# A change to a kernel

A Trainium2 kernel in raw Bass. Each change is traced through the code before it is run; then its result is given, and at the end why.

## The inputs

From the reference program:

~~~python
D_MODEL = 1024
BATCH = 1
SEQ = 512
DEPTH = 1
DEC_BATCH = 1
DEC_SEQ = 32
PAST_LEN = 256
CHUNK = 64
REC_BLOCK = CHUNK // 4
HG_HEADS = 4
HG_DK = 128
HG_DV = 128
GDN_HEADS = 4
GDN_DK = 128
GDN_DV = 128
CONV_W = 4
D_FF = -(-(8 * D_MODEL) // (3 * 256)) * 256
N_MOD = 6
EPS = 1e-6
HG_QK = HG_HEADS * HG_DK
HG_V = HG_HEADS * HG_DV
GDN_QK = GDN_HEADS * GDN_DK
GDN_V = GDN_HEADS * GDN_DV
CONV_CH = 2 * GDN_QK + GDN_V
IN_SIZES = (HG_QK, HG_QK, HG_V, HG_V, GDN_QK, GDN_QK, GDN_V, GDN_HEADS, GDN_HEADS, GDN_V, D_MODEL, D_MODEL)
D_IN = 2 * HG_QK + 2 * HG_V + 2 * GDN_QK + 2 * GDN_V + 2 * GDN_HEADS + 2 * D_MODEL
kernel_name = "hybrid_hgrn2_gdn_streaming_step"
_drawn_inputs = setup_inputs
def setup_inputs(seed: int = 0) -> dict:
    key = jax.random.key(seed)
    ks = jax.random.split(key, 24)
    nrm = lambda k, shape, scale: jax.random.normal(k, shape, jnp.float32) * scale
    dt = jnp.exp(jax.random.uniform(ks[15], (DEPTH, GDN_HEADS), jnp.float32, math.log(1e-3), math.log(1e-1)))
    return {
        "x_prompt": nrm(ks[0], (BATCH, SEQ, D_MODEL), 1.0),
        "x_sample": nrm(ks[1], (DEC_BATCH, DEC_SEQ, D_MODEL), 1.0),
        "state_hgrn": nrm(ks[2], (DEPTH, DEC_BATCH, HG_HEADS, HG_DK, HG_DV), 0.5),
        "state_gdn": nrm(ks[3], (DEPTH, DEC_BATCH, GDN_HEADS, GDN_DK, GDN_DV), 0.1),
        "state_conv": nrm(ks[4], (DEPTH, DEC_BATCH, CONV_W - 1, CONV_CH), 1.0),
        "c_prompt": nrm(ks[5], (BATCH, D_MODEL), 1.0),
        "c_sample": nrm(ks[6], (DEC_BATCH, D_MODEL), 1.0),
        "w_ada": nrm(ks[7], (DEPTH, D_MODEL, N_MOD * D_MODEL), 0.5 * D_MODEL ** -0.5),
        "b_ada": nrm(ks[8], (DEPTH, N_MOD * D_MODEL), 0.02),
        "norm_mix": 1.0 + nrm(ks[9], (DEPTH, D_MODEL), 0.02),
        "w_in": nrm(ks[10], (DEPTH, D_MODEL, D_IN), D_MODEL ** -0.5),
        "hg_lb": nrm(ks[11], (DEPTH, HG_QK), 1.0),
        "hg_norm": 1.0 + nrm(ks[12], (DEPTH, HG_DV), 0.02),
        "conv_w": nrm(ks[13], (DEPTH, CONV_W, CONV_CH), CONV_W ** -0.5),
        "gdn_a_log": jnp.log(jax.random.uniform(ks[14], (DEPTH, GDN_HEADS), jnp.float32, 1.0, 16.0)),
        "gdn_dt_bias": dt + jnp.log(-jnp.expm1(-dt)),
        "gdn_norm": 1.0 + nrm(ks[16], (DEPTH, GDN_DV), 0.02),
        "w_proj_a": nrm(ks[17], (DEPTH, HG_V, D_MODEL), HG_V ** -0.5),
        "w_proj_b": nrm(ks[18], (DEPTH, GDN_V, D_MODEL), GDN_V ** -0.5),
        "w_out": nrm(ks[19], (DEPTH, D_MODEL, D_MODEL), D_MODEL ** -0.5),
        "norm_ffn": 1.0 + nrm(ks[20], (DEPTH, D_MODEL), 0.02),
        "w_up": nrm(ks[21], (DEPTH, D_MODEL, 2 * D_FF), D_MODEL ** -0.5),
        "w_down": nrm(ks[22], (DEPTH, D_FF, D_MODEL), D_FF ** -0.5),
        "final_norm": 1.0 + nrm(ks[23], (D_MODEL,), 0.02),
    }
def setup_inputs(seed=0):
    import zlib
    import numpy as np
    out = dict(_drawn_inputs(seed))
    spreads = {}
    factors = {'state_hgrn': 4.965, 'hg_norm': 8.0, 'gdn_norm': 8.0, 'norm_ffn': 8.0, 'final_norm': 2.903}
    for name, (base, spread) in spreads.items():
        noise = np.random.default_rng([zlib.crc32(name.encode()), seed]).standard_normal(out[name].shape)
        drawn = base * np.exp(spread * noise) if base else spread * noise
        out[name] = jnp.asarray(drawn.astype(out[name].dtype))
    for name, factor in factors.items():
        out[name] = (out[name] * factor).astype(out[name].dtype)
    return out
~~~

## The kernel

This version passes the check below. Parts that the changes do not touch are left out, as marked.

~~~python
from contextlib import ExitStack
import numpy as np
import concourse.bass as bass
from concourse import mybir
F32 = mybir.dt.float32
F32R = mybir.dt.float32r
U32 = mybir.dt.uint32
ALU = mybir.AluOpType
ACT = mybir.ActivationFunctionType
P = 128
D = 1024
KD = D // P
SEQ, DEC = 512, 32
TOK = SEQ + DEC
HALF = TOK // 2
QUARTER = TOK // 4
NH = 4
CONV_W = 4
D_FF = 2816
KF = D_FF // P
QUAD = 32
EPS = 1e-6
RAW = 4
LEVELS = 7
N_CHUNK = SEQ // P
CHUNKS = N_CHUNK + 1
FILLS = [(0, 1), (2, 3), (4,)]
QSCALE = float(P) ** -0.5
EARLY = 4
THIRDS = [range(0, 3), range(3, 6), range(6, KD)]
PACK = 2 * N_CHUNK
LAST_SMALL = 4
STAGES = 4
PLAIN = 4
PART = 10
KP = KD // 2
DOWN_K = (KF - PART) // 2
SUM_BY = {1: "pool", 2: "dve", 4: "dve", 3: "pool"}
SUM_ORDER = (1, 2, 4, 3)
SUM_USED = {1: 2, 2: 3, 4: 4, 3: 5}
READS = (0, 1, 2, 4)
PREPARED = ("g", 1, 2, 4, 3, "d")
FIRST_HI = (1, 2, "g", 4, 3, "d")
FIRST_LO = (1, 2, "g", 4, 3, "d")
T4, B11, NT1, NT2, B22, T3, B21 = range(7)
B12 = 7
NORMED = (B11, B12, B22, B21)
SUMMED = (NT1, NT2, T4)
ROUNDED = (B11, NT1, B22, NT2, T3, B21, T4)
PRODUCTS = (("g", B11), (1, NT1), (2, NT2), (4, B22), (3, T3), ("g", B21), ("d", T4))
SUMS_AT = 3
ADA_TILES = 4 * KD
HK = D // 2
BETWEEN = [
    (('g_x', 0, 0), 1), (('g_y', 0, 2), 1), (('g_y', 0, 4), 4), (('g_y', 0, 6), 2), (('g_u', 0, 0), 3),
    (('g_o', 0, 0), 4), (('g_u', 0, 1), 1), (('split_next', 'hf', (0, 0)), 3), (('g_u', 0, 2), 1), (('g_o', 0, 2), 2),
    (('g_u', 0, 3), 4), (('g_gram', 1, 1), 2), (('g_tok', 1), 2), (('g_x', 1, 0), 4),
    (('split_next', 'hq', (0, 0)), 2), (('g_y', 1, 1), 1), (('g_y', 1, 2), 4), (('split_next', 'hq', (0, 1)), 1),
    (('g_y', 1, 3), 1), (('split_next', 'hf', (1, 0)), 3), (('g_y', 1, 4), 1), (('g_y', 1, 5), 3),
    (('split_next', 'hf', (1, 1)), 1), (('g_y', 1, 6), 2), (('split_next', 'og', 4), 3), (('g_o', 1, 0), 4),
    (('g_u', 1, 1), 2), (('g_o', 1, 1), 1), (('split_next', 'og', 6), 1), (('g_o', 1, 2), 1),
    (('g_u', 1, 3), 3), (('h_diag', 0), 1), (('h_level', 0, 1), 2), (('h_level', 0, 2), 3),
    (('split_next', 'hq', (1, 0)), 2), (('h_level', 0, 6), 4), (('split_next', 'og', 1), 3), (('h_o', 0, 1), 4),
    (('h_o', 0, 2), 1), (('h_o', 0, 3), 1), (('split_next', 'og', 3), 1), (('o_scale', 7), 1),
    (('h_level', 1, 2), 1), (('h_level', 1, 4), 1), (('h_level', 1, 6), 1), (('h_o', 1, 0), 4),
    (('o_scale', 2), 2), (('job', 'gate', ('b', 3)), 1), (('evac', 'pa', 1), 1), (('evac', 'pa', 2), 1),
    (('evac', 'pa', 3), 1), (('job', 'gate', ('a', 5)), 1), (('job', 'gate', ('b', 5)), 2),
    (('split_lo', 'pa', 5), 6), (('evac', 'pb', 5), 1), (('job', 'gate', ('a', 6)), 1),
    (('job', 'gate', ('b', 6)), 1), (('split_lo', 'pa', 6), 4), (('job', 'gate', ('a', 7)), 1),
    (('job', 'gate', ('b', 7)), 1), (('split_lo', 'pa', 7), 5), (('evac', 'pb', 7), 1),
]
O_ORDER = [4, 5, 6, 7, 0, 1, 2, 3]
COL = dict(hq=0, hf=512, hi=1024, hog=1536, gq=2048, gk=2560, gv=3072, gagb=3584, gz=3592,
           gate_a=4104, gate_b=5128)
EXT = CONV_W - 1 + SEQ + CONV_W - 1 + DEC
ROW = TOK + 8
CO = EXT - (CONV_W - 1)
SMP = SEQ + CONV_W - 1
VA = dict(b_ada=0, conv_w=48)
VB = dict(norm_mix=0, norm_ffn=8, final=16, hg=24, gdn=25, c=26, conv_state=42)
NA, NB = 96, 78
def length(c):
    return P if c < N_CHUNK else DEC
class Job:
    def __init__(self, w, nk, src, k0, group, first, last, m=P, cols=None):
        self.w, self.nk, self.src, self.k0, self.group = w, nk, src, k0, group
        self.first, self.last, self.m, self.cols = first, last, m, cols or m
def make_plan(t):
    jobs, groups, plan, quicks = [], [], [], []
    def tile(w, c0, m=P):
        return w[:, c0:c0 + m].rearrange("(k p) m -> p k m", p=P)
    def add(kind, arg, parts):
        g = len(groups)
        for n, part in enumerate(parts):
            plan.append(("job", len(jobs)))
            plan.append(("half", len(jobs)))
            jobs.append(Job(group=g, first=(n == 0), last=(n == len(parts) - 1), **part))
        groups.append((kind, arg, len(jobs) - 1))
        plan.append(("evac", g))
    def proj(kind, arg, c0):
        add(kind, arg, [dict(w=tile(t["w_in"], c0), nk=KD, src="h", k0=0)])
    def do(name, *arg):
        plan.append((name, *arg))
    def gdn_inputs(pair):
        return [lambda name=name, slot=slot, h=h:
                proj("conv", (name, pair, h, slot + h), COL[name] + (2 * pair + h) * P)
                for name, slot in (("gk", 2), ("gq", 0), ("gv", 4)) for h in range(2)]
    def hg_inputs(name, pair):
        return [lambda h=h: proj(name, (pair, h), COL[name] + (2 * pair + h) * P) for h in range(2)]
    def parts_of(*work, fine=False):
        mark = len(plan)
        for w in work:
            w()
        parts, head = [], []
        for s in plan[mark:]:
            if s[0] in ("job", "half"):
                job = jobs[s[1]]
                if fine:
                    for q, ks in enumerate(THIRDS):
                        parts.append([3.0 * len(ks) / KD, head + [s if q == 0 else ("more", s[1], int(s[0] == "half"), q)]])
                        if q == 0 and s[0] == "half":
                            parts[-1][1].append(("split_next", s[1]))
                        head = []
                    continue
                parts.append([3.0 * job.nk / KD, head + [s]])
                head = []
            else:
                parts[-1][1].append(s)
        del plan[mark:]
        return parts
    def braid(a, b):
        out, j = [], 0
        for i, x in enumerate(a):
            out.append(x)
            while j < len(b) and (j + 1) * len(a) <= (i + 1) * len(b):
                out.append(b[j])
                j += 1
        return out + b[j:]
    NEED = dict(g_gram=1.6, g_tok=2.8, g_row=2.4, g_x=1.0, g_y=1.2, g_w=1.0, g_u=1.0, g_o=1.3, h_diag=2.2, h_level=2.5, h_k=2.0,
                h_o=1.3, g_norm=0.6, onorm=0.4)
    def need(step):
        name = step[0]
        if step in (("g_u", 0, N_CHUNK), ("g_bcast", 1)):
            return (0.0, 2.0)[name == "g_bcast"] * NEED["g_u"]
        if name in ("g_u", "g_o", "h_o") and step[2] in (0, N_CHUNK):
            return (0.0, 2.0)[step[2] == N_CHUNK] * NEED[name]
        return NEED.get(name, 0.0)
    def weave(steps, parts):
        whole, cost = sum(need(x) for x in steps), sum(p[0] for p in parts)
        wanted = given = 0.0
        left = list(parts)
        for x in steps:
            plan.append(x)
            wanted += need(x) * cost / whole
            while left and given + left[0][0] / 2 <= wanted:
                c, out = left.pop(0)
                given += c
                plan.extend(out)
        for c, out in left:
            plan.extend(out)
    def duo(*adds):
        mark = len(plan)
        for one in adds:
            one()
        steps = plan[mark:]
        del plan[mark:]
        plan.append(("duo", *[s[1] for s in steps if s[0] == "job"]))
        plan.extend(s for s in steps if s[0] not in ("job", "half"))
    for c in range(3):
        do("x_sq", c)
    do("x_first", 0)
    do("x_sq", 3)
    do("x_first", 1)
    do("x_sq", 4)
    do("vectors")
    do("x_first", 2)
    do("c_cols")
    do("x_first", 3)
    do("x_first", 4)
    GK0, GK1, GQ0, GQ1 = range(4)
    do("split", GK0)
    do("ada_rows", 0)
    do("ada_T", 0)
    do("h1", 0)
    do("ada_rows", 1)
    do("gab", 0)
    do("part", GK0, (0,))
    do("ada_T", 1)
    do("part", GK0, (1,))
    do("split", GK1)
    do("h1", 1)
    do("part", GK1, (0, 1))
    do("gab", 1)
    do("part", GK0, (2, 3))
    do("ada_rows", 2)
    do("part", GK1, (2,))
    do("ada_T", 2)
    do("part", GK1, (3,))
    do("h1", 2)
    do("ada_rows", 3)
    do("gab", 2)
    do("part", GK0, (4,))
    do("ada_T", 3)
    do("part", GK0, (5,))
    do("part", GK1, (4, 5))
    do("h1", 3)
    do("sel")
    do("gab", 3)
    do("part", GK0, (6, 7))
    do("split_hi", GQ0)
    do("part", GK1, (6, 7))
    def gdn_steps(pair, extra):
        s = [("g_gram", pair, 0), ("g_gram", pair, 1), ("g_tok", pair), ("g_row", pair)]
        for lv in range(LEVELS):
            s.append(("g_x", pair, lv))
            if lv:
                s.append(("g_y", pair, lv))
        s.append(("g_w", pair))
        tail = []
        for cs in ((0, 4), (1,), (2,), (3,)):
            spread = [("g_bcast", 1)] if pair == 0 and N_CHUNK in cs else []
            tail += [[("g_u", pair, c) for c in cs] + spread, [("g_o", pair, c) for c in cs]]
        return s + [x for both in braid(tail, extra) for x in both] + [("g_end", pair)]
    def hg_steps(pair):
        s = ([("conv_out",)] if pair == 0 else []) + [("h_diag", pair)]
        s += [("h_level", pair, lv) for lv in range(LEVELS)]
        s.append(("h_k", pair))
        s += [("h_o", pair, c) for c in (0, 4, 1, 2, 3)]
        s.append(("h_end", pair))
        return s
    def norm_steps(heads):
        return [(name, n) for n in heads for name in ("o_sq", "onorm")]
    def around(work, inside, after):
        first, *rest = parts_of(work)
        plan.extend(first[1])
        for x in inside:
            do(*x)
        for p in rest:
            plan.extend(p[1])
        for x in after:
            do(*x)
    gk0, gk1, gq0, gq1, gv0, gv1 = gdn_inputs(0)
    mark = len(plan)
    gk0()
    gk1()
    del plan[mark:]
    do("evac", 0)
    do("split_lo", GQ0)
    do("gab_sum")
    around(gq0, [("split_hi", GQ1), ("taps", 0, 0), ("taps", 0, 1), ("gab_rows",), ("split_lo", GQ1), ("evac", 1),
                 ("g_sp",), ("taps", 1, 0), ("taps", 1, 1), ("g_a",)], [])
    around(gq1, [("g_scan",), ("g_sq", 0, 2), ("g_sq", 0, 3), ("g_norm", 0, 2)], [("g_rows",), ("c_load",)])
    around(gv0, [("g_sq", 0, 0), ("g_norm", 0, 3)], [("g_bcast", 0)])
    around(gv1, [("g_sq", 0, 1), ("g_norm", 0, 0), ("g_rel", 0)], [])
    gk0, gk1, gq0, gq1, gv0, gv1 = gdn_inputs(1)
    around(gk0, [("g_norm", 0, 1)], [])
    ahead = [[("g_sq", 1, 2)], [("g_sq", 1, 3)], [("g_norm", 1, 2)], [("g_sq", 1, 0)], [("g_norm", 1, 3)], [],
             [("g_sq", 1, 1)], [("g_norm", 1, 0)], [("g_rel", 1)], [("g_norm", 1, 1)]]
    weave(gdn_steps(0, ahead), parts_of(gk1, gq0, gq1, gv0, gv1, *hg_inputs("hf", 0), fine=True))
    def og(n):
        return lambda: proj("og", n, COL["hog" if n < NH else "gz"] + n % NH * P)
    def hg_rest(pair):
        def second():
            mark = len(plan)
            hq0()
            plan.insert(mark + 1, ("h_v", pair))
        hq0, hq1 = hg_inputs("hq", pair)
        return [*hg_inputs("hi", pair), second, hq1]
    weave(gdn_steps(1, []),
          parts_of(*hg_rest(0), *hg_inputs("hf", 1), *[og(n) for n in range(NH, 2 * NH)], fine=True))
    weave(braid(hg_steps(0), norm_steps(range(NH, 2 * NH))),
          parts_of(*hg_rest(1), *[og(n) for n in range(NH)], fine=True))
    def gate(k, m):
        return lambda: proj("gate", (k, m), COL["gate_" + k] + m * P)
    weave(braid(hg_steps(1), norm_steps(range(2))),
          parts_of(*[gate(k, m) for m in range(EARLY - 1) for k in "ab"], fine=True))
    around(gate("a", EARLY - 1), norm_steps([2])[:1] + norm_steps([3])[:1], norm_steps([2])[1:] + norm_steps([3])[1:])
    for k, m, inside, after in (("b", EARLY - 1, O_ORDER[0:1], O_ORDER[1:3]), ("a", EARLY, O_ORDER[3:4], O_ORDER[4:6]),
                                ("b", EARLY, O_ORDER[6:7], O_ORDER[7:8])):
        around(gate(k, m), [("ogate", n) for n in inside], [])
        if m < EARLY:
            evac = plan.pop()
            plan.extend([("split_hi", len(jobs) + 1), evac, ("split_lo", len(jobs) + 1)])
        for n in after:
            do("ogate", n)
    for m in range(KD):
        if m > EARLY:
            gate("a", m)()
            gate("b", m)()
        at = max(n for n, x in enumerate(plan) if x[0] == "evac")
        plan.insert(at, ("split_hi", len(jobs) + 1))
        do("split_lo", len(jobs) + 1)
        add("pb", m, [dict(w=tile(t["w_pb"], m * P), nk=NH, src="o", k0=NH)])
        add("pa", m, [dict(w=tile(t["w_pa"], m * P), nk=NH, src="o", k0=0)])
        if m == EARLY - 1:
            do("x_load")
    do("gain2")
    for m in range(KD):
        add("out", m, [dict(w=tile(t["w_out"], m * P), nk=KD, src="y", k0=0)])
    plan.insert(len(plan) - 1, ("split", len(jobs) + 1))
    def up(m):
        add("ffg", m, [dict(w=tile(t["w_up"], m * P), nk=KD, src="h2", k0=0)])
        add("ffu", m, [dict(w=tile(t["w_up"], D_FF + m * P), nk=KD, src="h2", k0=0)])
        do("up_mul", m)
    def quick(m):
        u = len(quicks)
        quicks.append((len(jobs), m))
        for c0 in (0, D_FF):
            jobs.append(Job(tile(t["w_up"], c0 + m * P), KD, "x7", 0, None, True, True))
        return u
    def prepare(u):
        return [("q_add", u, 1), ("q_hi", u, 1), ("q_add", u, 2), ("q_lo", u, 1), ("q_hi", u, 2), ("q_add", u, 4)], \
               [("q_hi", u, "g"), ("q_lo", u, 2), ("q_lo", u, "g"), ("q_hi", u, 4), ("q_add", u, 3)], \
               [("q_lo", u, 4), ("q_hi", u, 3), ("q_lo", u, 3), ("q_hi", u, "d"), ("q_lo", u, "d")]
    def quick_run(ms, rest):
        us = [quick(m) for m in ms]
        for u in us:
            nxt = u + 1 if u < us[-1] else None
            for p in range(len(PRODUCTS)):
                do("q_mul", u, p)
            if u == us[1]:
                do("q_read", u, 0)
            if u > us[0]:
                do("q_a", u - 1, 0)
                do("q_hi", u, "d")
                do("q_ahi", u - 1)
                do("q_lo", u, "d")
                do("q_alo", u - 1)
            if u != us[1]:
                do("q_read", u, 0)
            if u == us[0]:
                do("q_read", u, 1)
                plan.extend(rest)
            if nxt is None:
                do("split", len(jobs))
            else:
                do("q_hi", nxt, "g")
                do("q_lo", nxt, "g")
                do("q_add", nxt, 1)
            if u > us[0]:
                do("q_read", u, 1)
            if u == us[1]:
                do("q_read", u, 2)
            if nxt is not None:
                do("q_hi", nxt, 1)
            if u != us[1]:
                do("q_read", u, 2)
            if nxt is not None:
                do("q_add", nxt, 2)
                do("q_lo", nxt, 1)
                do("q_hi", nxt, 2)
            do("q_c12", u)
            if u == us[0]:
                do("q_read", u, 3)
            do("q_silu", u, 1)
            if nxt is not None:
                do("q_add", nxt, 4)
                do("q_hi", nxt, 4)
                do("q_lo", nxt, 2)
            if u > us[0]:
                do("q_read", u, 3)
            do("q_c22", u)
            do("q_a", u, 1)
            if nxt is not None:
                do("q_lo", nxt, 4)
                do("q_add", nxt, 3)
            do("q_c11", u)
            if nxt is not None:
                do("q_hi", nxt, 3)
                do("q_lo", nxt, 3)
            do("q_silu", u, 0)
        do("q_a", us[-1], 0)
        do("q_ahi", us[-1])
        do("q_alo", us[-1])
    def behind_step(step, *steps):
        at = plan.index(step) + 1
        plan[at:at] = steps
    u0 = len(jobs)
    for n in range(2):
        do("first_chunks", u0 + n)
    do("split", u0 + 2)
    do("sums")
    for b in NORMED:
        do("x_norm", b)
    for b in (B11, B12, B22):
        do("x_shift", b)
    mark = len(plan)
    duo(lambda: up(0))
    for m in range(1, PLAIN):
        up(m)
    evac = [s for s in plan[mark:] if s[0] == "evac"]
    rest = {n: [] for n in range(len(evac))}
    sums, high, low = prepare(0)
    rest[0] = [("x_hi", B11)]
    rest[1] = [("x_sum", NT2), ("x_lo", B11), ("up_mul", 0)]
    rest[2] = [("x_hi", NT1), ("x_shift", B21), ("x_sum", T3), ("x_lo", NT1), ("x_hi", B22)]
    rest[3] = [("up_mul", 1), ("x_hi", NT2), ("x_sum", T4), ("x_lo", B22), ("x_hi", T3)]
    rest[4] = [("x_hi", B21), ("x_lo", NT2), ("x_lo", T3), ("x_hi", T4)]
    rest[5] = [sums[0], ("up_mul", 2), sums[1], ("x_lo", B21), *sums[2:]]
    rest[6] = [*high, ("x_lo", T4), low[0]]
    del plan[mark:]
    plan.append(("duo", u0, u0 + 1))
# ... lines 403 to 446 left out
    def behind(at, steps, stops):
        while plan[at][0] not in stops:
            x = plan[at]
            if x[0] == "evac" and "conv" in stops and groups[x[1]][0] == "conv":
                break
            at += 1
            if x[0] in steps or x[0] == "g_x" and "conv" in stops and x[2] == 0:
                break
        return at
    for g, x in enumerate(groups):
        if x[0] == "conv" and g > 1:
            at = plan.index(("evac", g)) + 1
            if x[2] in cut:
                stops = ("conv", "g_sq", "g_tok", "g_gram", "h_diag")
                at = behind(at, ("g_y", "g_u", "g_o"), stops)
                plan.insert(at, ("taps", g, 0))
                plan.insert(behind(at + 1, ("g_y", "g_u", "g_o"), stops), ("taps", g, 1))
                continue
            while plan[at][0] not in ("job", "g_y", "g_u"):
                at += 1
            plan[at + 1:at + 1] = [("taps", g, 0), ("taps", g, 1)]
    plan.insert(plan.index(("gain2",)), ("ada_sum",))
    for n in range(len(plan) - 1, -1, -1):
        if plan[n][0] in ("g_norm", "onorm"):
            stops = ("g_norm", "onorm", "g_rel", "g_gram", "ogate", "h_diag", "duo")
            woven = any(x[0] == "more" for x in plan[n - 12:n])
            at = behind(n + 1, ("g_u", "g_o", "h_level", "h_o"), stops) if woven else n + 1
            plan.insert(at, ("g_scale" if plan[n][0] == "g_norm" else "o_scale", *plan[n][1:]))
    def key(step):
        name = step[0]
        if name == "evac":
            return (name, *groups[step[1]][:2])
        if name in ("job", "half", "more", "split_next", "split", "split_hi", "split_lo"):
            return (name, *groups[jobs[step[1]].group][:2], *step[2:])
        return step
# ... lines 482 to 487 left out
    for before, count in BETWEEN:
# ... lines 489 to 495 left out
def bank_users(step):
    name, a = step[0], step[1:]
    n = len(FILLS)
    return {
        "vectors": ["dve"] * 2, "x_first": ["act", "dve"] if name == "x_first" and a[0] < N_CHUNK else ["act"], "sums": ["act"] * 2, "onorm": ["act"] * 2,
        "ada_rows": ["act"], "ada_T": ["dve", None, None] if name == "ada_T" and a[0] < STAGES - 1 else ["dve"],
        "gab": ["act"] if name == "gab" and a[0] == STAGES - 1 else [], "gab_sum": ["act"] * 2, "g_rows": ["dve"], "g_norm": ["act"] * 2, "g_bcast": ["act"] * n, "g_gram": ["dve"] * n,
        "g_tok": ["act"] * n + ["dve"] * n, "g_row": ["dve"] * n,
        "g_x": ["dve" if name == "g_x" and a[1] == 0 else "act"],
# ... lines 505 to 510 left out
GROUP_USER = dict(conv="act", hi="act", hq="act", hf="act", og="act",
                  gate="act", pa="dve", pb="dve", out="dve", ffg="dve", ffu="dve", down="dve", down_a="dve")
def build(nc, t, outs):
# ... lines 514 to 542 left out
    def nth(at):
        return sum(s[0] == plan[at][0] for s in plan[:at])
# ... lines 545 to 547 left out
    assert all(s[1] == i for i, s in enumerate(s for s in plan if s[0] == "evac"))
    sq_no = {n: sum(x[0] in ("g_sq", "o_sq") for x in plan[:n]) for n in range(len(plan))}
    ctx = ExitStack()
    with ctx:
        def sb(name, shape, dt=F32):
            return ctx.enter_context(nc.sbuf_tensor(name, shape, dt))
        def sem(name):
            return ctx.enter_context(nc.semaphore(name))
# ... lines 556 to 575 left out
        rn = sb("rn", [P, 2, TOK])
        sel = nc.alloc_sbuf_tensor_at("sel", [NH, NH, P], F32, offset=rn_at)
        sq_at = (nc.sbuf_base + 31) // 32 * 32
        sq = sb("sq", [P, 2, TOK])
# ... lines 580 to 587 left out
        def at(phase, name, shape, dt=F32, off=None):
            if off is None:
                off = where[phase]
                where[phase] = off + (int(np.prod(shape[1:])) * 4 + 31) // 32 * 32
                assert where[phase] <= base + room, (phase, name, where[phase] - base, room)
            return nc.alloc_sbuf_tensor_at(name, shape, dt, offset=off)
# ... lines 594 to 610 left out
        S = at("rec", "S", [P, 3, 2, P])
        relT = at("rec", "relT", [P, CHUNKS, 2, P])
        N = at("rec", "N", [P, CHUNKS, 2, P], off=base + 0 * tile)
        PT = at("rec", "PT", [P, CHUNKS, 2, P], off=base + 1 * tile)
# ... lines 615 to 654 left out
        def ada_tile(u):
            return w_ada_0[u % 4] if u < early_units else w_ada_1[(u - early_units) % 4]
        def ada_place(u):
            return u % 4 if u < early_units else 4 + (u - early_units) % 4
        def ada_landed(u):
            return 16 * sum(ada_place(x) == ada_place(u) for x in range(u + 1))
        def og_row(hd):
            if hd < NH:
                return o_gate_h[:, hd, :]
            return (ext[:, 0:TOK], cy[:, 0:TOK], o_gate_z[:, 0, :], o_gate_z[:, 1, :])[hd - NH]
        def gate_row(k, m):
            j = 2 * m + k
            if m >= EARLY:
                return gate[:, k, :]
            return gate_mid[:, j, :] if j < 4 else gate_low[:, j - 4, :] if j < 7 else gate_one[:, 0, :]
# ... lines 670 to 699 left out
        def a_tile(m):
            j = m if m < PART else m - PART
            return a_near[:, j, :, :] if j < 5 else a_far[:, j - 5, :, :]
        def weights(i):
            if i in aside:
                return w_aside[aside[i]]
            return w_hi[:, nth_ring[i] % 2, :, :], w_lo[:, nth_ring[i] % 2, :, :]
        src = dict(h=(h_hi, h_lo), o=(o_hi, o_lo), y=(y_hi, y_lo), h2=(h_hi, h_lo))
        def moving(job, k, cols_):
            if job.src == "a":
                return tuple(a_tile(job.k0 + k)[:, part, cols_] for part in range(2))
            return tuple(x[:, job.k0 + k, cols_] for x in src[job.src])
        def quick_weights(u, what):
            if what == "g":
                i = quicks[u][0]
                return w_hi[:, nth_ring[i] % 2, :, :], w_lo[:, nth_ring[i] % 2, :, :]
            if what == "d":
                return d_hi[:, :, :], d_lo[:, :, :]
            return sum_hi[:, what - 1, :, :], sum_lo[:, what - 1, :, :]
        G = ctx.enter_context(nc.psum_tensor("G", [P, 2, 2, 512], F32))
        R = ctx.enter_context(nc.psum_tensor("R", [P, 4, 512], F32))
# ... lines 721 to 740 left out
        fill_done = sem("fill_done")
        bank_user = dict(act=sem("bank_read_act"), dve=sem("bank_read_dve"))
        eps_set = sem("eps_set")
# ... lines 744 to 767 left out
        sel_ready = sem("sel_ready")
# ... lines 769 to 800 left out
        def toks(c):
            return slice(c * P, c * P + length(c))
        def fill_view(bank, cs, square=True):
            L = length(cs[0])
            w = L if square else P
            return R[0:L if square is not None else P, bank, 0:len(cs) * 2 * w].rearrange(
                "p (c h t) -> p c h t", c=len(cs), h=2)
        def feat_view(bank, cs):
            L = length(cs[0])
            return R[:, bank, 0:len(cs) * 2 * L].rearrange("p (c h t) -> p c h t", c=len(cs), h=2)
        def heads_view(slots, cs):
            L = length(cs[0])
            return slots[:, :, cs[0] * P:cs[0] * P + len(cs) * L].rearrange("p h (c t) -> p c h t", t=L)
        def bc(ap, n):
            return ap.unsqueeze(len(ap.shape)).broadcast_to([*ap.shape, n])
        def mid(ap, n):
            return ap.unsqueeze(1).broadcast_to([ap.shape[0], n, ap.shape[1]])
        def slot_view(g):
            return G[:, slot_of(g), :, 0:HALF]
        def halves(ap):
            return ap.rearrange("p (n t) -> p n t", n=2)
        def wait_bank(eng, n):
            who, k = freed[n]
            eng.wait_ge(bank_user[who], k)
        def wait_slot(eng, g):
            who, k = slot_freed[g]
            eng.wait_ge(slot_user[who], k)
        def wait_group(eng, g):
            done = groups[g][2] + 1
            eng.wait_ge(job_done, done)
        PIECES = [(0, 0, slice(0, HALF), slice(0, HALF)),
                  (0, 1, slice(0, SEQ - HALF), slice(HALF, SEQ)),
                  (1, 1, slice(SEQ - HALF, HALF), slice(SEQ, TOK))]
        GROUPS = [slice(0, SEQ), slice(SEQ, TOK)]
        norms = {}
        for n, s in enumerate(plan):
            norms[n] = sum(dict(sums=1, onorm=1, g_norm=1).get(x[0], 0) for x in plan[:n])
        Y_ORDER = [("dve", 2), ("act", 3), ("dve", N_CHUNK), ("dve", 0), ("act", 1)]
        SPLIT = 2 * P
        Y_CUT = 3 * P
        TAIL = [range(2, CHUNKS), range(0, 2)]
        LAST = [(slice(SPLIT, TOK), [slice(SPLIT, SEQ), slice(SEQ, TOK)]), (slice(0, SPLIT), [slice(0, SPLIT)])]
        head_norms = {n: sum(dict(onorm=1, g_norm=1).get(x[0], 0) for x in plan[:n]) for n in range(len(plan))}
        last_bank = {n: first_fill[n] + len(bank_users(s)) - 1 for n, s in enumerate(plan)}
        def spot(*step):
            return plan.index(step)
        def joined(x, cs):
            L = length(cs[0])
            return x[0:L, cs[0]:cs[-1] + 1, :, 0:L].rearrange("p c h t -> p (c h) t")
        def out_view(h0, c):
            return o[:, h0:h0 + 2, toks(c)]
        def scores(pair):
            return N if pair == 0 else PT
        def packed(b, n=PACK):
            return R[:, b, 0:n * QUAD].rearrange("p (m t) -> p m t", m=n)
        def quad(j):
            return slice(j * QUAD, (j + 1) * QUAD)
        def block_of(x, r, c):
            return x[quad(r), 0:N_CHUNK, :, quad(c)].rearrange("p c h t -> p (c h) t")
        def corner_of(x):
            return x[0:P // 2, 0:N_CHUNK, :, P // 2:P].rearrange("p c h t -> p (c h) t")
        def corner(b):
            return R[0:P // 2, b, 0:PACK * P // 2].rearrange("p (m t) -> p m t", m=PACK)
        groups_at = {(kind, arg): g for g, (kind, arg, _) in enumerate(groups)}
        def last_state(n):
            return first_fill[max(i for i in range(n) if plan[i][0] in ("g_o", "h_o"))]
        def last_group(kinds, pair):
            return max(g for g, x in enumerate(groups) if x[0] in kinds and x[1][0] == pair)
        for n, x in enumerate(plan):
            if x[0] in ("g_sq", "o_sq"):
                assert head_norms[n] >= sq_no[n] - 1, x
        def unit(name, pair):
            return pair if name[0] == "g" else 2 + pair
# ... lines 874 to 878 left out
        def slot_of(g):
            return (g + sum(groups_before[f] <= g and (run_last[f] - f + 1) % 2 for f in groups_before)) % 2
        def run_before(g):
            return next((f for f in groups_before if g - groups_before[f] in (0, 1)), None)
        def q_bank(u, which):
            first = run_first[u]
            s = slot_of(groups_before[first] - 2)
            if which == "x":
                return G[:, (s + u - first) % 2, 0, 0:HALF]
            return G[:, s if which == "y" else 1 - s, 1, 0:HALF]
        def raw_block(u, i, j):
            at_ = (quicks[u][0] + i - 1) % RAW
            return raw[:, at_, j - 1:KD:2, :]
        def x_block(b):
            return b12[:, :, :] if b == B12 else x7[:, b, :, :]
        def wait_sum(eng, u, what):
            who = SUM_BY[what]
            own = [s for s in SUM_ORDER if SUM_BY[s] == who]
            eng.wait_ge(sum_ready[who], len(own) * u + own.index(what) + 1)
        def sum_of(u, what):
            if what in (1, 3):
                return raw_block(u, 2, 1), raw_block(u, 2, 2) if what == 1 else raw_block(u, 1, 1)
            return w_sum[:, what // 2 - 1, :, :], raw_block(u, 1, what // 2)
        def a_no(u):
            return 4 * KD + quicks[u][1]
        def q_halves(ap):
            return ap[:, 0:HALF], ap[:, HALF:TOK]
        block = ctx.enter_context(nc.Block())
        @block.sync
        def _(sp):
# ... lines 909 to 912 left out
            def load(i):
                if i - RAW in quick_at:
                    u, h = quick_at[i - RAW]
                    sp.wait_ge(q_lo_done, 6 * u + 5 + h)
                elif i >= RAW:
                    sp.wait_ge(w_hi_done, nth_split[i - RAW] + 1)
                    sp.wait_ge(w_lo_done, nth_split[i - RAW] + 1)
                job = jobs[i]
                sp.dma_start(raw[:, i % RAW, 0:job.nk, 0:job.cols], job.w).then_inc(w_in[i % RAW], 16)
# ... lines 922 to 929 left out
            sp.dma_start(gab_sel[:, :, :], t["gate_select"]).then_inc(const_in, 16)
            sp.dma_start(sel[:, :, :], t["head_select"]).then_inc(const_in, 16)
            sp.dma_start(masks_c[:, :, :], t["level_masks_c"]).then_inc(const_in, 16)
            sp.wait_ge(fill_done, last_bank[spot("x_first", N_CHUNK)] + 1)
# ... lines 934 to 955 left out
        def wait_weights(eng, i):
            eng.wait_ge(w_in[i % RAW], landed[i])
        @block.gpsimd
        def _(pool):
# ... lines 960 to 962 left out
            def load_unit():
                pool.dma_start(Tc[:, :, :], mid(t["unit_c"], PACK + 2)).then_inc(Tc_unit, 16)
            def load_state(u):
                name = "state_gdn" if u < 2 else "state_hgrn"
                pair = u % 2
                pool.dma_start(S[:, 2, :, :], t[name][0, 0, 2 * pair:2 * pair + 2].rearrange("h d v -> d h v"))\
                    .then_inc(state_in, 16)
            def load_unit_of_ada(u):
                if u == early_units:
                    pool.wait_ge(fill_done, last_bank[spot("h_o", 1, N_CHUNK - 1)] + 1)
                pool.dma_start(ada_tile(u)[:, :], t["w_ada_t"][u // ADA_TILES, u % ADA_TILES])\
                    .then_inc(unit_in[ada_place(u)], 16)
            for n, step in enumerate(plan):
                name = step[0]
                if name == "c_load":
                    pool.wait_ge(fill_done, last_bank[n - 1] + 1)
                    pool.wait_ge(row_lo, 2)
# ... lines 980 to 985 left out
                if name == "ada_part" and step[2] and step[1] + 4 < 2 * ADA_TILES:
                    pool.wait_ge(unit_used, step[1] + 1)
                    load_unit_of_ada(step[1] + 4)
                if name == "g_sp":
                    pool.wait_ge(fill_done, last_bank[spot("ada_T", STAGES - 1)] + 1)
                    pool.memset(row_parts[:, :, :].bitcast(F32), 0.0).then_inc(pad_zero, 1)
# ... lines 992 to 1041 left out
        def _(act):
# ... lines 1043 to 1046 left out
            def ln_exp_tables():
                if loaded[0] != "ln_exp":
                    act.preload_act_table_set("natural_log_exp_and_others")
                    loaded[0] = "ln_exp"
            def link(ins):
                steps[0] += 1
                ins.then_inc(act_step, 1)
                act.wait_ge(act_step, steps[0])
            def split_weights(i):
                job = jobs[i]
                wait_weights(act, i)
                if i in aside:
                    act.wait_ge(job_done, i - 2)
                elif nth_ring[i] >= 2:
                    act.wait_ge(job_done, ring[nth_ring[i] - 2] + 1)
                act.activation(weights(i)[0][:, 0:job.nk, 0:job.m], raw[:, i % RAW, 0:job.nk, 0:job.m],
                               ACT.Copy).then_inc(w_hi_done, 1)
            def split_val(dst, src=None):
                v = seen["val"]
                seen["val"] += 1
                act.wait_ge(val_ready, v + 1)
                act.activation(dst, val[:, v % 2, :] if src is None else src, ACT.Copy).then_inc(hi_ready, 1)
            def conv_silu():
                if not pend:
                    return
                dst = pend.pop()
                act.wait_ge(cy_ready, seen["conv"])
                loaded[0] = "silu"
                act.activation(dst[:, 0:SEQ], cy[:, 0:SEQ], ACT.Silu)
                act.activation(dst[:, SEQ:TOK], cy[:, SMP:SMP + DEC], ACT.Silu).then_inc(conv_ready, 1)
            def rnorm(n, count):
                q, bank = norms[n], first_fill[n]
                dst = rn[:, q % 2, :]
                ln_exp_tables()
                if q >= 2:
                    act.wait_ge(rn_used, q - 1)
                for k, cols_ in enumerate(GROUPS):
                    act.wait_ge(fill_done, bank + k + 1)
                    act.activation(dst[:, cols_], R[:, (bank + k) % 4, 0:cols_.stop - cols_.start], ACT.Ln,
                                   bias=eps[:, 0:1], scale=1.0 / count).then_inc(bank_user["act"], 1)
                wait_bank(act, bank + 1)
                act.activation(dst, dst, ACT.Exp, scale=-0.5).then_inc(rn_ready, 1)
            def square(n, x):
                j = sq_no[n] % 2
                act.activation(sq[:, j, :], x, ACT.Square)
                act.activation(sq_hi[:, j, :], x, ACT.Square).then_inc(squared, 1)
            def read_banks(n, k0, pieces, func=ACT.Copy, scale=1.0):
                for k, (dst, view) in enumerate(pieces):
                    act.wait_ge(fill_done, first_fill[n] + k0 + k + 1)
                    act.activation(dst, view((first_fill[n] + k0 + k) % 4), func, scale=scale)\
                        .then_inc(bank_user["act"], 1)
            def chunk_pieces(dst, square, feat=False):
                out = []
                for cs in FILLS:
                    L = length(cs[0])
                    d = dst[0:P if feat else L, cs[0]:cs[-1] + 1, :, 0:L if (square or feat) else P]
                    out.append((d, (lambda b, cs=cs: feat_view(b, cs)) if feat
                                else (lambda b, cs=cs: fill_view(b, cs, square))))
                return out
# ... lines 1106 to 1109 left out
            for n, step in enumerate(plan):
# ... lines 1111 to 1190 left out
                elif name == "c_cols":
# ... lines 1192 to 1195 left out
                    act.activation(c_cols[:, :, 0:2], vT[:, NA + VB["c"]:NA + VB["c"] + 2 * KD]
                                   .rearrange("p (g k) -> p k g", g=2), ACT.Silu).then_inc(c_sig, 1)
                elif name in ("sums", "onorm", "g_norm"):
                    rnorm(n, dict(sums=D, onorm=P, g_norm=1)[name])
                elif name == "c_silu":
                    act.wait_ge(c_in, 64)
                    loaded[0] = "silu"
                    act.activation(c_first[:, :, :], c_first[:, :, :], ACT.Silu).then_inc(c_part_ready, 1)
                    act.activation(c_part[:, :, :], c_part[:, :, :], ACT.Silu).then_inc(c_part_ready, 1)
                elif name == "sel":
                    act.wait_ge(pad_zero, 2)
                    act.wait_ge(ones_set, 1)
                    act.wait_ge(const_in, 48)
                    act.activation(sel_r[0:NH, :, :], sel[:, :, :], ACT.Copy)
                    act.activation(sel_r[QUAD:QUAD + NH, :, :], sel[:, :, :], ACT.Copy).then_inc(sel_ready, 1)
                elif name == "ada_rows":
                    read_banks(n, 0, [(ada_rows[:, a[0] % 2, :], lambda b: R[:, b, 0:P])])
# ... lines 1213 to 1221 left out
                elif name == "h1":
                    act.wait_ge(gain_ready, a[0] + 1)
                    for k in (2 * a[0], 2 * a[0] + 1):
# ... lines 1225 to 1228 left out
                        ins.then_inc(hi_ready, 1)
                elif name == "g_sp":
                    ln_exp_tables()
                    wait_bank(act, last_bank[spot("gab_sum")])
# ... lines 1233 to 1235 left out
                    act.activation(rows[:, 1, :], rows[:, 1, :], ACT.Ln, bias=ones[0:NH, 0:1].bitcast(F32)).then_inc(sp_log, 1)
                elif name == "g_a":
                    ln_exp_tables()
                    act.wait_ge(sp_ready, 1)
# ... lines 1240 to 1242 left out
                    act.activation(row_parts[0:NH, 0, :], rows[:, 0, :], ACT.Copy).then_inc(row_hi, 1)
                elif name == "g_rows":
                    act.wait_ge(pg_ready, 1)
                    act.activation(row_parts[0:NH, 1, :], rows[:, 3, :], ACT.Copy).then_inc(row_hi, 1)
                elif name == "g_sq":
                    if seen["conv"] in (conv_no[a] + 1, 12):
                        conv_silu()
# ... lines 1250 to 1407 left out
        def _(dve):
# ... lines 1409 to 1411 left out
            def link(ins):
                steps[0] += 1
                ins.then_inc(dve_step, 1)
                dve.wait_ge(dve_step, steps[0])
            def read(ins):
                ins.then_inc(bank_user["dve"], 1)
            def split_weights(i):
                job = jobs[i]
                dve.wait_ge(w_hi_done, nth_split[i] + 1)
                hi, lo = (w[:, 0:job.nk, 0:job.m] for w in weights(i))
                dve.tensor_tensor(lo, raw[:, i % RAW, 0:job.nk, 0:job.m], hi.bitcast(F32),
                                  ALU.subtract).then_inc(w_lo_done, 1)
            def low_parts(keep=0):
                while len(later) > keep:
                    v, hi, lo, shift, x = later.pop(0)
                    dve.wait_ge(hi_ready, v + 1)
                    if shift is None:
                        ins = dve.tensor_tensor(lo, x, hi.bitcast(F32), ALU.subtract)
                    else:
                        for g, cols_ in enumerate(GROUPS):
                            ins = dve.scalar_tensor_tensor(lo[:, cols_], val[:, v % 2, cols_], shift[:, g:g + 1],
                                                           hi[:, cols_].bitcast(F32), ALU.add, ALU.subtract)
                    ins.then_inc(lo_ready, 1)
            def new_val(hi, lo, shift=None, x=None):
                v = seen["val"]
                seen["val"] += 1
                low_parts(1)
                if v >= 2:
                    dve.wait_ge(lo_ready, v - 1)
                later.append((v, hi, lo, shift, val[:, v % 2, :] if x is None else x))
                return later[-1][-1]
            def rnorm(n):
                dve.wait_ge(rn_ready, norms[n] + 1)
                return rn[:, norms[n] % 2, :]
            def bank(n, k):
                dve.wait_ge(fill_done, first_fill[n] + k + 1)
                return (first_fill[n] + k) % 4
            def copy_packed(n, dst, mask, lv):
                b = bank(n, 0)
                read(dve.copy_predicated(dst[:, :, :], mid(mask[:, lv, :].bitcast(U32), PACK + 2), packed(b, PACK + 2)))
            def turn_packed(n):
                wait_bank(dve, first_fill[n])
                dve.transpose(Uc[:, :, :], Tc[:, :, :]).then_inc(Uc_ready, 1)
            def square_lo(n):
                j = sq_no[n] % 2
                dve.wait_ge(squared, order[n] + 1)
                dve.tensor_tensor(sq_lo[:, j, :], sq[:, j, :], sq_hi[:, j, :].bitcast(F32), ALU.subtract).then_inc(sq_ready, 1)
# ... lines 1459 to 1474 left out
            for n, step in enumerate(plan):
# ... lines 1476 to 1634 left out
                elif name == "gab_rows":
# ... lines 1636 to 1641 left out
                    dve.scalar_tensor_tensor(rows[:, 1, :], rows[:, 0, :], -2.0, rows[:, 1, :], ALU.mult,
                                             ALU.add).then_inc(x_rows, 1)
                elif name == "g_a":
                    dve.wait_ge(sp_log, 2)
                    dve.tensor_tensor(rows[:, 0, :], rows[:, 0, :], rows[:, 1, :], ALU.add).then_inc(sp_ready, 1)
                elif name == "taps":
                    what, pair, h, slot = groups[a[0]][1]
                    c = seen["conv"]
# ... lines 1650 to 1660 left out
                    dve.scalar_tensor_tensor(cy[:, :], ext[:, 3:3 + CO], w[3], cy[:, :], ALU.mult, ALU.add).then_inc(cy_ready, 1)
                elif name == "g_scan":
                    dve.wait_ge(a_ready, 1)
                    for c in range(CHUNKS):
# ... lines 1665 to 1668 left out
                    dve.tensor_tensor(row_parts[QUAD:QUAD + NH, 0, :], rows[:, 0, :], row_parts[0:NH, 0, :].bitcast(F32),
                                      ALU.subtract).then_inc(row_lo, 1)
                elif name == "g_rows":
                    dve.wait_ge(row_hi, 2)
                    dve.tensor_tensor(row_parts[QUAD:QUAD + NH, 1, :], rows[:, 3, :], row_parts[0:NH, 1, :].bitcast(F32),
# ... lines 1674 to 1688 left out
                    link(ins)
                elif name == "g_sq":
                    pair, k = a
                    dve.wait_ge(conv_ready, conv_no[pair, k] + 1)
# ... lines 1693 to 1696 left out
                elif name == "g_scale":
                    pair, k = a
                    x = inp[:, pair, k, :]
                    r_ = rnorm(spot("g_norm", *a))
                    dve.scalar_tensor_tensor(x, x, QSCALE if k < 2 else 1.0, r_, ALU.mult, ALU.mult)\
                        .then_inc(rn_used, 1)
                elif name == "g_rel":
                    pair = a[0]
                    wait_bank(dve, last_bank[spot("g_bcast", pair)])
                    for c in range(CHUNKS):
                        L = length(c)
# ... lines 1708 to 1711 left out
                elif name == "g_gram":
                    pair = a[0]
                    for k, cs in enumerate(FILLS if a[1] == 0 else []):
                        b = bank(n, k)
                        L = length(cs[0])
# ... lines 1717 to 1723 left out
                    for k, cs in enumerate(FILLS if a[1] == 1 else []):
                        b = bank(n, k)
                        L = length(cs[0])
# ... lines 1727 to 1769 left out
                elif name == "g_u":
                    pair, c = a
                    L = length(c)
# ... lines 1773 to 1867 left out
                elif name == "tail":
                    dve.wait_ge(tok_rn, a[0] + 1)
                    wait_bank(dve, last_bank[spot("y_t", KD - 2)])
                    for c in TAIL[a[0]][::2]:
                        L = length(c)
# ... lines 1873 to 1948 left out
        def _(pe):
            seen = dict(s=0, lo=0)
            def fill(n, k, products, banks=1):
                f = first_fill[n] + k
                if f >= 4:
                    wait_bank(pe, f - 4)
                for make in products:
                    ins = make(f % 4)
                ins.then_inc(fill_done, banks)
# ... lines 1958 to 1979 left out
            def mm(out, lhsT, rhs, start=True, stop=True):
                return lambda b: pe.matmul(out(b), lhsT, rhs, start=start, stop=stop, skip_group_check=True)
            def tr(out, in_):
                return lambda b: pe.transpose(out(b), in_, ident[0:in_.shape[0], 0:in_.shape[0]])
            def each(cs):
                return [(i, c, h) for i, c in enumerate(cs) for h in range(2)]
            def quads(lhsT, rhs):
                return [mm(lambda b, m=2 * c + h, j=j: packed(b)[quad(j), m, :], lhsT(c, h, j), rhs(c, h, j))
                        for c in range(N_CHUNK) for h in range(2) for j in range(4)] + \
                       [mm(lambda b, h=h: packed(b, PACK + 2)[0:DEC, PACK + h, :], lhsT(N_CHUNK, h, 0), rhs(N_CHUNK, h, 0))
                        for h in range(2)]
            def sums_of(n, k, x):
                fill(n, k, [mm(lambda b: R[:, b, 0:SEQ], ones[:, :].bitcast(F32), x[:, 0:SEQ])])
                fill(n, k + 1, [mm(lambda b: R[:, b, 0:DEC], ones[:, :].bitcast(F32), x[:, SEQ:TOK])])
            def sums_of_parts(n, hi, lo):
                for j, cols_ in enumerate(GROUPS):
                    fill(n, j, [mm(lambda b: R[:, b, 0:cols_.stop - cols_.start], ones[:, :], hi[:, cols_], True, False),
                                mm(lambda b: R[:, b, 0:cols_.stop - cols_.start], ones[:, :], lo[:, cols_], False, True)])
            def wait_lv(pair, lv):
                wait_bank(pe, last_bank[spot("g_y", pair, lv)])
            pe.wait_ge(ident_in, 16)
            for n, step in enumerate(plan):
# ... lines 2002 to 2118 left out
                        def added(b):
                            pe.wait_ge(acc_ready, 1)
                            return pe.matmul(R[:, b, 0:cols_.stop - cols_.start], ones[:, :].bitcast(F32), acc[:, cols_],
                                             start=True, stop=True, skip_group_check=True)
                        fill(n, k, [added])
                elif name == "tail":
                    turn, chunks = a[0], TAIL[a[0]]
                    pe.wait_ge(acc_part, 2)
                    def last_squares(b):
                        pe.wait_ge(acc_ready, 2 + turn)
# ... lines 2129 to 2135 left out
                    if turn == 0:
                        fill(n, 2, [tr(lambda b: R[0:DEC, b, 0:P], y[:, SEQ:TOK])])
                elif name in ("g_norm", "onorm"):
                    pe.wait_ge(sq_ready, head_norms[n] + 1)
                    j = head_norms[n] % 2
                    if name == "onorm":
                        sums_of_parts(n, sq_hi[:, j, :], sq_lo[:, j, :])
                    else:
                        sums_of(n, 0, sq[:, j, :])
                elif name == "g_rows":
                    pe.wait_ge(pg_ready, 1)
                    fill(n, 0, [tr(lambda b, c=c, j=j: R[0:length(c), b, c * 8 + 4 * j:c * 8 + 4 * j + 4],
# ... lines 2148 to 2156 left out
                elif name == "g_gram":
                    pair = a[0]
                    pe.wait_ge(rn_used, max(norms[spot("g_norm", pair, k)] for k in ((2, 3), (0, 1, 2, 3))[a[1]]) + 1)
                    q, k_ = inp[:, pair, 0:2, :], inp[:, pair, 2:4, :]
                    y = (k_, q)[a[1]]
# ... lines 2162 to 2223 left out
                elif name == "g_u":
                    pair, c = a
                    L = length(c)
# ... lines 2227 to 2242 left out
                elif name in ("g_o", "h_o"):
                    pair, c = a
                    L = length(c)
# ... lines 2246 to 2305 left out
_INS = ["x_prompt", "x_sample", "state_hgrn", "state_gdn", "c_prompt", "c_sample", "w_in",
        "hg_lb", "w_proj_a", "w_proj_b", "w_out", "w_up", "w_down"]
_IN_VECTORS = ["b_ada", "conv_w", "norm_mix", "norm_ffn", "final_norm", "hg_norm", "gdn_norm", "c_prompt", "c_sample",
               "state_conv", "gdn_dt_bias", "gdn_a_log"]
_OUTS = [(1, SEQ, D), (1, DEC, D), (1, 1, NH, P, P), (1, 1, NH, P, P), (1, 1, CONV_W - 1, 12 * P),
         (1, 1, NH, P, P), (1, 1, NH, P, P), (1, 1, CONV_W - 1, 12 * P)]
def constants():
# ... lines 2313 to 2319 left out
    small = np.tile(small, (P // QUAD, 1, 1)).astype(np.float32)
# ... lines 2321 to 2326 left out
    low = np.tile(low, (P // QUAD, 1, 1)).astype(np.float32)
    return {"level_masks": np.stack(levels, 1).astype(np.float32), "level_masks_t": low, "unit_c": unit, "level_masks_c": small,
            "head_select": select, "gate_select": gates.reshape(P, 4, QUAD + NH)}
def by_feature(prompt, sample):
    x = np.concatenate([prompt[0], sample[0]]).reshape(TOK, KD, P)
    return x.transpose(2, 1, 0)
def vectors(x):
    row = lambda *names: np.concatenate([x[n].reshape(-1, P) for n in names])
    return (row("b_ada", "conv_w"),
            row("norm_mix", "norm_ffn", "final_norm", "hg_norm", "gdn_norm", "c_prompt", "c_sample", "state_conv"),
            np.concatenate([x["gdn_dt_bias"], x["gdn_a_log"]]).T)
def by_output(w_ada):
    w = w_ada[0][:, 2 * D:].reshape(2, HK, ADA_TILES, P)
    return w.transpose(0, 2, 3, 1)
def by_stage(w_ada):
    w = w_ada[0][:, :2 * D].reshape(KD, P, 2, STAGES, 2 * P)
    return w.transpose(3, 2, 1, 0, 4)
def kernel(**inputs):
# ... lines 2345 to 2350 left out
    for name, value in [*((n, inputs[n]) for n in _INS), *constants().items(), ("x_t", x_t), ("vectors_a", vectors_a),
# ... lines 2352 to 2356 left out
        t[name] = nc.dram_tensor(f"in_{name}", a.shape, mybir.dt.from_np(a.dtype), kind="ExternalInput").ap()
# ... lines 2358 to 2360 left out
    outs = [nc.dram_tensor(f"out_{i}", shape, F32, kind="ExternalOutput").ap() for i, shape in enumerate(_OUTS)]
# ... lines 2362 to 2365 left out
~~~

## The check

Each version is built for the chip and then run in the instruction-level simulator with its race detector on. The run must end, and the outputs must be finite and agree with the reference within bounds. A version can fail by a data race, a semaphore race, a deadlock, NaN or inf, wrong values, a read of memory that it has not written, or a refusal by the build. The simulator fills memory that was never written with NaN and refuses most reads of bytes that still belong to an earlier tile.

## Change 1, to the kernel above

~~~diff
--- before.py
+++ after.py
@@ -204,7 +204,6 @@
     do("part", GK0, (5,))
     do("part", GK1, (4, 5))
     do("h1", 3)
-    do("sel")
     do("gab", 3)
     do("part", GK0, (6, 7))
     do("split_hi", GQ0)
@@ -248,7 +247,7 @@
     do("split_lo", GQ0)
     do("gab_sum")
     around(gq0, [("split_hi", GQ1), ("taps", 0, 0), ("taps", 0, 1), ("gab_rows",), ("split_lo", GQ1), ("evac", 1),
-                 ("g_sp",), ("taps", 1, 0), ("taps", 1, 1), ("g_a",)], [])
+                 ("sel",), ("g_sp",), ("taps", 1, 0), ("taps", 1, 1), ("g_a",)], [])
     around(gq1, [("g_scan",), ("g_sq", 0, 2), ("g_sq", 0, 3), ("g_norm", 0, 2)], [("g_rows",), ("c_load",)])
     around(gv0, [("g_sq", 0, 0), ("g_norm", 0, 3)], [("g_bcast", 0)])
     around(gv1, [("g_sq", 0, 1), ("g_norm", 0, 0), ("g_rel", 0)], [])
~~~

### Trace

1. Hunk 1 deletes `do("sel")` between `("h1", 3)` and `("gab", 3)`. Hunk 2 inserts `("sel",)` in the `gq0` `around` list, between `("evac", 1)` and `("g_sp",)`. The step reads `sel` (overlaid on `rn` at `rn_at`), writes `sel_r`, waits on `pad_zero`, `ones_set` and `const_in`, and increments `sel_ready`. No shape, pool or size changes.

2. New ScalarE order from the old place: h1(3), gab(3), the GK and GQ0 splits, evac 0, gab_sum, split_hi GQ1, evac 1, sel, g_sp, g_a, then the squares and g_norm(0,2). Only one instance of the step exists before and after, so `sel_ready` ends with the same single increment.

3. Can `pad_zero >= 2` now block? The printed Pool line is `if name == "g_sp": pool.wait_ge(fill_done, last_bank[spot("ada_T", STAGES - 1)] + 1)`, then `pool.memset(row_parts...)...then_inc(pad_zero, 1)`. The step g_sp comes after sel in the plan, both before and after the edit. Pool runs its own stream and has no need of ScalarE's sel for this memset. Its fill is that of ada_T(3), which stands before both positions of sel. The second increment is in the unprinted part of the Pool stream. If it sits in a Pool branch for sel or g_sp, Pool reaches it after earlier plan steps only. ScalarE has already passed strictly more earlier work at the new place, so a cycle through ScalarE work ahead of sel is less possible than before.

4. The other two waits: `const_in >= 48` is met by the three loads `gab_sel`, `sel` and `masks_c`, 16 each, all issued near the top of the sync stream. All three must be complete for 48 if no other increment is mixed in; the edit alters no increment. `ones_set >= 1` is an early setting. Both only become easier with delay.

5. Is `sel` still intact at the later read? It takes NH × P × 4 = 2048 bytes per partition on partitions 0 to 3, inside `rn[:, 0, :]` of 544 × 4 = 2176 bytes. The printed writer of `rn` is ScalarE's `rnorm`, called for `sums`, `onorm` and `g_norm`. `norms` is 0 for the first of them, g_norm(0,2), so it writes exactly row 0. That step is in `around(gq1, ...)`, wholly after `around(gq0, ...)`. The steps now crossed include gab(3), gab_sum, gab_rows, evac 0, evac 1, taps(0,·) and the splits. The printed ones write `rows`, `cy`, and `w_hi`/`w_lo`; the evac and gab bodies are left out.

6. Could the first `rnorm` overwrite `sel` while the copy still reads it? Both are ScalarE, whose queue the Trainium skill's PSUM page describes as strict FIFO. Strict issue alone is not taken as completion. The `rnorm` write has `act.wait_ge(fill_done, bank + k + 1)`; that fill follows `pe.wait_ge(sq_ready, head_norms[n] + 1)`, fed by VectorE after `dve.wait_ge(squared, ...)` or by the square itself. The square is a ScalarE instruction issued after sel. Between sel and it also stand g_sp and g_a, which exchange semaphores with VectorE (`sp_log`, `sp_ready`). The copy has long drained by then.

7. Did anything lean on sel's wait for `pad_zero`? `row_parts` is zeroed by Pool and then written by ScalarE in g_a: `act.activation(row_parts[0:NH, 0, :], ...).then_inc(row_hi, 1)`. If that write relies on the wait inside sel, sel still precedes g_a in ScalarE's stream. VectorE writes `row_parts[QUAD:QUAD + NH, 0, :]` in g_scan, after `dve.wait_ge(a_ready, 1)`, a result of g_a. In g_rows its write follows `dve.wait_ge(row_hi, 2)`. Both lie behind the moved wait.

8. Who reads `sel_r`? Its rows 0..3 and 32..35 match the hi and lo rows of `row_parts`, which fits the broadcast g_bcast(0), in the `after` list of gv0. Its TensorE body is left out, so the `sel_ready` wait there is not visible. The parts of `row_parts` exist only after g_scan, so a product of the two cannot be earlier than sel's new place. The gab steps use the separate `gab_sel` constant.

9. Does the plan surgery shift? The `taps` insertion acts for `g > 1`; groups 0 and 1 are explicit. The evac order is unchanged, so its assertion holds. `c_load` uses `last_bank[n - 1]`; its predecessor is still g_rows. The visible `bank_users` entries name no sel, though that dictionary is partly left out. The function is Copy, which the Trainium skill says every table set has, so the later position changes no table need.

10. Weighing: the riskiest access is the later read of `sel` in memory shared with `rn`; its first printed overwriter, `rnorm` for g_norm(0,2), stays behind it. An unprinted waiter on `sel_ready` between the two positions is the remaining doubt. The forecast is that the version passes.

Verdict before the run: it passes the check (chance of passing: 90 in 100).

### Result

The version passed the check. It also gave the right result on a Trainium2 chip.

## Why change 1 passed

A near version failed with a data race:

~~~text
RaceCondition: Single-core race (core 0)
WRITE(rn) without proper synchronization with prior op READ(sel_49) which is Activation instruction #84, but this WRITE is only synchronized with Activation instructions through #82.
Prior Instruction I-1034 : ACT Activation out=[dt.float32r@sel_r_set+16384:[[512, 4], [1, 512]]] in=[dt.float32@sel_49_set:[[512, 4], [1, 512]], 0, 1, 0] func=ActivationFunctionType.Copy  update:S[sel_ready]++1
Current Instruction I-1037 : ACT Activation wait:S[fill_done]>=29 out=[dt.float32@rn_set:[[1088, 128], [1, 512]]] in=[dt.float32@R_set:[[2048, 128], [1, 512]], dt.float32@eps_set:[[1, 128], [1, 1]], 1, 0] func=ActivationFunctionType.Ln  update:S[bank_read_act]++1
~~~

From that version to this one:

~~~diff
--- before.py
+++ after.py
@@ -248,6 +248,6 @@
     do("gab_sum")
     around(gq0, [("split_hi", GQ1), ("taps", 0, 0), ("taps", 0, 1), ("gab_rows",), ("split_lo", GQ1), ("evac", 1),
-                 ("g_sp",), ("taps", 1, 0), ("taps", 1, 1), ("g_a",)], [])
-    around(gq1, [("sel",), ("g_scan",), ("g_sq", 0, 2), ("g_sq", 0, 3), ("g_norm", 0, 2)], [("g_rows",), ("c_load",)])
+                 ("sel",), ("g_sp",), ("taps", 1, 0), ("taps", 1, 1), ("g_a",)], [])
+    around(gq1, [("g_scan",), ("g_sq", 0, 2), ("g_sq", 0, 3), ("g_norm", 0, 2)], [("g_rows",), ("c_load",)])
     around(gv0, [("g_sq", 0, 0), ("g_norm", 0, 3)], [("g_bcast", 0)])
     around(gv1, [("g_sq", 0, 1), ("g_norm", 0, 0), ("g_rel", 0)], [])
~~~

The place that could break is the overlay: `sel` lies in row 0 of `rn`, and the first `rnorm`, for g_norm(0, 2), writes that row with Ln. The rule comes from the message: the checker wants a semaphore chain from the copy's read to that write, although both are Activation instructions.

In the near version `("sel",)` stood in `around(gq1, ...)`, after `("g_a",)`. The copy was #84, and the Ln's `fill_done` wait proved Activation work only through #82. So no Activation instruction issued after the copies fed that fill. VectorE likely makes the squares of this g_norm itself; that body is left out.

In this version `("sel",)` stands before `("g_sp",)`. ScalarE then issues the Ln of g_sp with `then_inc(sp_log, 1)` after both copies. VectorE takes `dve.wait_ge(sp_log, 2)` in g_a before its later g_sq work. TensorE's g_norm takes `pe.wait_ge(sq_ready, head_norms[n] + 1)`, and its fill gives the `fill_done` for which the Ln waits. The chain now passes through an Activation instruction behind the copies, so it covers them. The copy into `row_parts` with `row_hi`, printed in g_a, also comes later than sel.

The Trainium skill calls ScalarE's queue strict FIFO; whether the near order would harm a chip was not run.

The trace in hindsight. The forecast was right. Step 6 decided it, through the clause that g_sp and g_a "exchange semaphores with VectorE (`sp_log`, `sp_ready`)". Its other leg is false: "The square is a ScalarE instruction issued after sel". Were that so for the square feeding this g_norm, the near version's wait would cover Activation #84; the message gives only #82. The sizes recount: 4 × 128 × 4 = 2048 bytes and 544 × 4 = 2176 bytes. Steps 3 and 8 rested on left-out lines, the second `pad_zero` increment and the waiter on `sel_ready`; the pass settles that neither blocks or races in the simulator. Step 2 misplaces the GK splits: the printed plan has `do("split", GK0)` and `do("split", GK1)` well before `do("h1", 3)`, so only the GQ0 and GQ1 splits lie between the two places of sel; nothing in the forecast rests on it.

To carry over. When a compute step that reads memory overlaid by a later buffer is moved, check that its own increment, that of a compute instruction issued after it on its engine, or one on or after an explicit drain of that engine behind it, still signals into the wait chain of the first overwriter, even when reader and overwriter share an engine, unless there an explicit drain stands between them.
